# A change to a kernel

A Trainium2 kernel in raw Bass. Each change is traced through the code before it is run; then its result is given, and at the end why.

## The inputs

From the reference program:

~~~python
D_MODEL = 1024
BATCH = 1
SEQ = 1024
DEPTH = 1
CHUNK = 64
N_META = 16
D_CONV = D_MODEL
CONV_W = 3
N_FOX_HEADS = 16
FOX_HEAD_DIM = 64
D_ATT = N_FOX_HEADS * FOX_HEAD_DIM
N_GROUPS = 4
EXPERTS_PER_GROUP = 8
N_EXPERTS = N_GROUPS * EXPERTS_PER_GROUP
TOP_K_IN_GROUP = 2
D_EXPERT = 512
Q_BLOCK = 128
MOE_BLOCK = 128
EPS = 1e-6
SPLIT_SIZES = (D_CONV, D_CONV, D_CONV, D_ATT, D_ATT, D_ATT, N_FOX_HEADS, D_MODEL, D_MODEL)
IN_COLS = sum(SPLIT_SIZES)
kernel_name = "hybrid_conv_fox_hiermoe_block"
_drawn_inputs = setup_inputs
def setup_inputs(seed: int = 0) -> dict:
    key = jax.random.key(seed)
    ks = jax.random.split(key, 24)
    nrm = lambda k, shape, s: jax.random.normal(k, shape, jnp.float32) * s
    Dm = D_MODEL
    return {
        "x": nrm(ks[0], (BATCH, SEQ, Dm), 1.0),
        "meta_tokens": nrm(ks[1], (N_META, Dm), 1.0),
        "norm1_g": 1.0 + nrm(ks[2], (DEPTH, Dm), 0.02),
        "w_in": nrm(ks[3], (DEPTH, Dm, IN_COLS), Dm ** -0.5),
        "b_forget": jax.random.uniform(ks[4], (DEPTH, N_FOX_HEADS), jnp.float32, 1.0, 4.0),
        "conv_w": nrm(ks[5], (DEPTH, CONV_W, D_CONV), CONV_W ** -0.5),
        "w_conv_out": nrm(ks[6], (DEPTH, D_CONV, Dm), D_CONV ** -0.5),
        "q_norm_g": 1.0 + nrm(ks[7], (DEPTH, FOX_HEAD_DIM), 0.02),
        "k_norm_g": 1.0 + nrm(ks[8], (DEPTH, FOX_HEAD_DIM), 0.02),
        "w_att_out": nrm(ks[9], (DEPTH, D_ATT, Dm), D_ATT ** -0.5),
        "w_merge_out": nrm(ks[10], (DEPTH, Dm, Dm), Dm ** -0.5),
        "norm2_g": 1.0 + nrm(ks[11], (DEPTH, Dm), 0.02),
        "w_router_group": nrm(ks[12], (DEPTH, Dm, N_GROUPS), Dm ** -0.5),
        "b_router_group": nrm(ks[13], (DEPTH, N_GROUPS), 0.01),
        "w_router_expert": nrm(ks[14], (DEPTH, Dm, N_EXPERTS), Dm ** -0.5),
        "b_router_expert": nrm(ks[15], (DEPTH, N_EXPERTS), 0.01),
        "w_exp_gate": nrm(ks[16], (DEPTH, N_EXPERTS, Dm, D_EXPERT), Dm ** -0.5),
        "w_exp_up": nrm(ks[17], (DEPTH, N_EXPERTS, Dm, D_EXPERT), Dm ** -0.5),
        "w_exp_down": nrm(ks[18], (DEPTH, N_EXPERTS, D_EXPERT, Dm), D_EXPERT ** -0.5),
    }
def setup_inputs(seed=0):
    import zlib
    import numpy as np
    out = dict(_drawn_inputs(seed))
    spreads = {}
    factors = {'q_norm_g': 5.332, 'k_norm_g': 6.167, 'b_router_group': 5.889, 'b_router_expert': 4.175}
    for name, (base, spread) in spreads.items():
        noise = np.random.default_rng([zlib.crc32(name.encode()), seed]).standard_normal(out[name].shape)
        drawn = base * np.exp(spread * noise) if base else spread * noise
        out[name] = __import__('jax').numpy.asarray(drawn.astype(out[name].dtype))
    for name, factor in factors.items():
        out[name] = (out[name] * factor).astype(out[name].dtype)
    return out
~~~

## The kernel

This version passes the check below. Parts that the changes do not touch are left out, as marked.

~~~python
from contextlib import ExitStack
import concourse.bass as bass
from concourse import mybir
F32 = mybir.dt.float32
F32R = mybir.dt.float32r
BF16 = mybir.dt.bfloat16
I32 = mybir.dt.int32
ALU = mybir.AluOpType
ACT = mybir.ActivationFunctionType
AX = mybir.AxisListType
P = 128
BANK = 512
D = 1024
KT = D // P
SEQ = 1024
NB = SEQ // P
META = 16
L = SEQ + META
H, HD = 16, 64
NG, EPG = 4, 8
NE = NG * EPG
# ... lines 22 to 24 left out
SLOTS = 2 * SEQ
XROWS = SLOTS + P
MAXBLK = SLOTS // P + NE - 1
# ... lines 28 to 33 left out
        self.base = (nc.sbuf_base + 63) // 64 * 64
        self.size = nc.sbuf_top - self.base
    def at(self, name, offset, shape, dtype=F32):
        n = 4
        for s in shape[1:]:
            n *= s
        if dtype == BF16:
            n //= 2
        assert offset + n <= self.size, (name, offset + n, self.size)
        return self.nc.alloc_sbuf_tensor_at(name, shape, dtype, offset=self.base + offset)
def f32(ap):
    return ap.bitcast(F32)
def gate(eng, sem, value, passed):
    eng.wait_ge(sem, value)
    eng.sem_inc(passed, 1)
# ... lines 49 to 52 left out
def norm1(nc, mem, sem, ctx, io, hT):
    h_hi, h_lo = hT
    base = 66560
    x_sb = [mem.at(f"n1_x{i}", base + 4096 * i, [P, D]) for i in range(2)]
    xn = [mem.at(f"n1_xn{i}", base + 8192 + 4096 * i, [P, D]) for i in range(2)]
    g_b = mem.at("n1_g", base + 16384, [P, D])
    sq = mem.at("n1_sq", base + 20480, [P, D])
    stat = mem.at("n1_stat", base + 24576, [P, 8])
    epsc = io["eps"]
    ident = io["ident"]
    pT = [ctx.enter_context(nc.psum_tensor(f"n1_T{i}", [P, KT, P], F32)) for i in range(2)]
    x_in = [sem(f"n1_x_in{i}") for i in range(2)]
    g_in, consts = sem("n1_g_in"), sem("n1_consts")
    squared, rms, recip, xn_done, turned, hi_done, lo_done = (
        sem("n1_" + s) for s in ("squared", "rms", "recip", "xn_done", "turned", "hi", "lo"))
    x_blocks = io["x"].rearrange("b (t p) d -> (b t) p d", p=P)
# ... lines 69 to 72 left out
    with nc.Block() as block:
# ... lines 74 to 97 left out
        def _(act):
            def front(n, s):
                r = rows(n)
                act.wait_ge(x_in[s], 16 * ((n + 2 - s) // 2) if isinstance(n, int) else 8 * (n - s) + 16)
                act.activation(sq[0:r, :], x_sb[s][0:r, :], ACT.Square,
                               accum_out=stat[0:r, s:s + 1]).then_inc(squared, 1)
# ... lines 104 to 107 left out
            def back(n, s):
                r = rows(n)
                act.wait_ge(turned, n + 3)
                act.activation(h_hi[:, :, hcols(n, r)], pT[s][:, :, 0:r], ACT.Copy).then_inc(hi_done, 1)
# ... lines 112 to 124 left out
        def _(dve):
            dve.sem_inc(xn_done, 2)
            dve.sem_inc(recip, 2)
            dve.sem_inc(lo_done, 2)
            def front(n, s):
                r = rows(n)
                dve.wait_ge(rms, n + 1)
                dve.reciprocal(stat[0:r, 4 + s:5 + s], stat[0:r, 2 + s:3 + s]).then_inc(recip, 1)
                dve.wait_ge(recip, n + 3)
                dve.wait_ge(turned, n + 1)
                dve.scalar_tensor_tensor(out=xn[s][0:r, :], in0=x_sb[s][0:r, :],
                                         scalar=stat[0:r, 4 + s:5 + s], in1=g_b[0:r, :],
                                         op0=ALU.mult, op1=ALU.mult).then_inc(xn_done, 1)
# ... lines 138 to 155 left out
        def _(pe):
            pe.sem_inc(turned, 2)
            pe.wait_ge(consts, 3)
            def turn(n, s):
                r = rows(n)
                pe.wait_ge(xn_done, n + 3)
# ... lines 162 to 164 left out
                last.then_inc(turned, 1)
# ... lines 166 to 171 left out
class WeightUnits:
    def __init__(self, mem, sem, name, base, slots):
# ... lines 174 to 180 left out
        self.hi_done, self.lo_done, self.used, self.passed = (
            sem(f"{name}_{s}") for s in ("whi", "wlo", "wused", "passed"))
# ... lines 183 to 195 left out
        last = None
# ... lines 197 to 202 left out
def conv_merge(nc, mem, sem, ctx, io, hT, cT):
    h_hi, h_lo = hT
    conv_hi_sb, conv_lo_sb = cT
    base = 132096
# ... lines 207 to 228 left out
    y0_done, y1_done, conv_hi, conv_lo, fchain, f_out, stored = (
        sem("cm_" + s) for s in ("y0", "y1", "conv_hi", "conv_lo", "fchain", "f_out", "stored"))
    sgb_done, part_done, part_stored, sgb_stored, passed, part_free, sgb_free = (
        sem("cm_" + s) for s in ("sgb", "part", "part_stored", "sgb_stored", "pool_passed", "part_free", "sgb_free"))
    w_in, w_conv = io["w_in"][0], io["w_conv_out"][0]
    with nc.Block() as block:
# ... lines 235 to 249 left out
        def _(pool):
            pool.wait_ge(fchain, 10)
            one_rows = ones[0:H, :].bitcast(F32R)
            for r, c in enumerate((c_hi, c_lo)):
                pool.dma_start(io["qb"][:, HD + r, :], c[:, 0:SEQ]).then_inc(stored, 16)
                pool.dma_start(io["qb"][:, HD + 2 + r, :], one_rows[:, 0:SEQ]).then_inc(stored, 16)
                pool.dma_start(io["kb"][:, HD + r, :], one_rows).then_inc(stored, 16)
            for r, c in enumerate((fa, fx)):
                c = c[:].bitcast(F32R)
                pool.dma_start(io["kb"][:, HD + 2 + r, 0:META], c[:, SEQ:L]).then_inc(stored, 16)
                pool.dma_start(io["kb"][:, HD + 2 + r, META:L], c[:, 0:SEQ]).then_inc(stored, 16)
            with pool.Fori(0, KT) as m:
                gate(pool, part_done, m + 2, passed)
                pool.dma_start(io["part"][bass.ds(m, 1)].rearrange("a p t -> p (a t)"), part[:]).then_inc(part_stored, 16)
                gate(pool, sgb_done, m + 2, passed)
                pool.dma_start(io["sgb"][bass.ds(m, 1)].rearrange("a p t -> p (a t)"), sgb[:]).then_inc(sgb_stored, 16)
# ... lines 266 to 269 left out
            pool.wait_ge(stored, 160)
        @block.scalar
        def _(act):
# ... lines 273 to 283 left out
            with act.Fori(0, KT) as m:
# ... lines 285 to 291 left out
                act.activation(y0[:], z[:, 0:SEQ], ACT.Copy,
                               scale=cw[:, bass.ds(m, 1), 0]).then_inc(y0_done, 1)
                ring.split_hi(act, 3 * m + 4, 1, m + 1)
                act.wait_ge(evac[2], m + 2)
                act.activation(conv_hi_sb[:, bass.ds(m, 1), :], cv[:], ACT.Copy).then_inc(conv_hi, 1)
# ... lines 297 to 404 left out
def qkv(nc, mem, sem, ctx, io, hT):
    h_hi, h_lo = hT
    HPC = BANK // HD
    CT = BANK // P
    base = 66560
# ... lines 410 to 413 left out
    t_hi = mem.at("qk_thi", base, [P, 2, CT, L], F32R)
    t_lo = mem.at("qk_tlo", base + 33280, [P, 2, CT, L], F32R)
# ... lines 416 to 418 left out
    sq = mem.at("qk_sq", base + 12288, [P, BANK])
# ... lines 420 to 423 left out
    ident = io["ident"]
    mm = [ctx.enter_context(nc.psum_tensor(f"qk_mm{i}", [P, BANK], F32)) for i in range(3)]
    pT = [ctx.enter_context(nc.psum_tensor(f"qk_T{i}", [P, CT, P], F32)) for i in range(3)]
# ... lines 427 to 429 left out
    (whi, wlo, w_used, sp_passed, pool_passed, mm_done, sq_done, summed, rms_done,
     rstd_done, freed, turned, t_hi_done, evac, gains_in, gains, stored, v_done, pe_passed) = (sem("qk_" + n) for n in names)
# ... lines 432 to 434 left out
    PASSES = dict(q=(0, 0, NB), k=(2, 2 * NB, NB + 1), v=(4, 2 * NB + 2 * (NB + 1), NB + 1))
# ... lines 436 to 440 left out
        first = t * P if gcol == 2 else META + t * P if t < NB else 0
        return tile[:, bass.ds(c, 1), :, first:first + rows(t)].rearrange("p a ct t -> p (a ct) t")
    with nc.Block() as block:
# ... lines 444 to 458 left out
        def _(pool):
# ... lines 460 to 464 left out
            pool.affine_select(out=eye[:], in_=eye[:], compare_op=ALU.not_equal, fill=1.0, base=0,
                               pattern=[[-1, P]], channel_multiplier=1)
            pool.affine_select(out=mask[:], in_=mask[:], compare_op=ALU.is_ge, fill=NEG, base=0,
                               pattern=[[-1, P]], channel_multiplier=1)
            pool.affine_select(out=maskT[:], in_=maskT[:], compare_op=ALU.is_ge, fill=NEG, base=0,
                               pattern=[[1, P]], channel_multiplier=-1)
            pool.affine_select(out=sel[:], in_=sel[:], compare_op=ALU.is_ge, fill=0.0, base=-MROW,
                               pattern=[[-2, NB]], channel_multiplier=1).then_inc(masks, 1)
            pool.wait_ge(masks, 5)
            pool.affine_select(out=sel[:], in_=sel[:], compare_op=ALU.is_ge, fill=0.0, base=MROW + 1,
                               pattern=[[2, NB]], channel_multiplier=-1)
            for name in ("q", "k"):
                n0, g0, blocks = PASSES[name]
                width = SEQ if name == "q" else L
                with pool.Fori(0, 2) as c:
# ... lines 480 to 482 left out
                    for part, row, tile in places:
                        heads = io[part][:, row:row + HD, :].rearrange("(c ct h) d t -> h c d ct t", c=2, h=2)
                        for h in range(2):
                            pool.dma_start(heads[h, bass.ds(c, 1)].rearrange("a d ct t -> (a d) ct t"),
                                           tile[h * HD:(h + 1) * HD, bass.ds(c, 1), :, 0:width]
                                           .rearrange("p a ct t -> p (a ct) t")).then_inc(stored, 16)
                    if name == "q":
                        pool.wait_ge(stored, 96 * c + 96)
                        pool.sem_inc(t_free, 1)
            pool.wait_ge(stored, 320)
# ... lines 493 to 517 left out
        def _(act):
            def front(g, t):
# ... lines 520 to 522 left out
                act.activation(sq[0:r, :], mm[t % 3][0:r, :], ACT.Square).then_inc(sq_done, 1)
# ... lines 524 to 526 left out
            def back(g, t, c, gcol):
                act.wait_ge(turned, g + (t + 3))
# ... lines 529 to 532 left out
            for gcol, name in ((2, "q"), (1, "k")):
                n0, g0, blocks = PASSES[name]
# ... lines 535 to 546 left out
            n0, g0, blocks = PASSES["v"]
# ... lines 548 to 558 left out
        def _(dve):
# ... lines 560 to 565 left out
            def norm(g, t):
# ... lines 567 to 573 left out
                dve.wait_ge(turned, g + (t + 1))
# ... lines 575 to 585 left out
            for gcol, name in ((2, "q"), (1, "k")):
                n0, g0, blocks = PASSES[name]
# ... lines 588 to 599 left out
        def _(pe):
            pe.sem_inc(w_used, 7)
            pe.sem_inc(turned, 2)
# ... lines 603 to 620 left out
            def turn(g, t):
# ... lines 622 to 629 left out
                last.then_inc(turned, 1)
            for name in ("q", "k"):
                n0, g0, blocks = PASSES[name]
# ... lines 633 to 639 left out
            n0, g0, blocks = PASSES["v"]
# ... lines 641 to 643 left out
def attention(nc, mem, sem, ctx, io, aT):
# ... lines 645 to 648 left out
    base = 65536
    tiles = {}
    for name, rows, cols in (("qa", P, SEQ), ("qb", MROW + MR, SEQ), ("ka", P, L), ("kb", MROW + MR, L)):
# ... lines 652 to 667 left out
    zero = mem.at("at_zero", base + 1408, [P, L])
    ident = io["ident"]
# ... lines 670 to 677 left out
    (consts, rows_done, s_done, max_done, chain, nt_done, m_turned, m_done, st_done,
     exp_done, pv_done, o_done, inverted, divided, o_hi, o_lo, sp_passed, pool_passed, pe_passed) = (sem("at_" + n) for n in names)
# ... lines 680 to 696 left out
        first = max(0, kb - QB * c) if kb < NB else 0
        return slice(P * first, BANK), (META if kb == NB else P), (0 if kb == NB else META + P * kb)
    def at(hp, par, n=0):
        return 2 * NBL * hp + (NBL * par + n)
# ... lines 701 to 704 left out
        first = 2 * (n - FIRST_PIECES)
# ... lines 706 to 713 left out
        head(0, 0, first=True)
# ... lines 715 to 720 left out
    with nc.Block() as block:
        @block.sync
        def _(sp):
            with sp.Fori(0, H // 2) as hp:
                for par in range(2):
                    gate(sp, pv_done, at(hp, par - 1) + CREDIT, sp_passed)
                    v = io["v"][:, bass.ds(hp * P + par * HD, HD)]
                    cols = slice(par * HD, (par + 1) * HD)
                    sp.dma_start(v_sb[par][:, 0:NB, cols], v[0:SEQ].rearrange("(b p) d -> p b d", p=P))\
                      .then_inc(v_in[par], 16)
                    sp.dma_start(v_sb[par][0:META, NB, cols], v[SEQ:L]).then_inc(v_in[par], 16)
# ... lines 732 to 748 left out
        def _(act):
# ... lines 750 to 755 left out
            def exp(hp, par, n):
                c, kb = BLOCKS[n]
                cols, r, _ = geometry(c, kb)
# ... lines 759 to 787 left out
        def _(dve):
            dve.sem_inc(o_lo, 2)
            dve.memset(zero[:], 0.0).then_inc(consts, 1)
# ... lines 791 to 819 left out
            def invert(hp, c, quarter):
                if quarter == 0:
                    dve.wait_ge(o_done, 8 * hp + (2 * c + 6))
                cols = slice(quarter * P, (quarter + 1) * P)
                dve.reciprocal(sums[c][:, cols], sums[c][:, cols]).then_inc(inverted, 1)
# ... lines 825 to 859 left out
        def _(pe):
# ... lines 861 to 877 left out
            def scores(hp, par, n):
                c, kb = BLOCKS[n]
                cols, r, a = geometry(c, kb)
# ... lines 881 to 894 left out
            def values(hp, par, n):
                c, kb = BLOCKS[n]
                cols, r, _ = geometry(c, kb)
# ... lines 898 to 907 left out
            def turn(hp, par):
                pe.wait_ge(nt_done, 2 * hp + (par + 1))
                pe.sem_inc(pe_passed, 1)
                pe.transpose(pm[0:MROW + MR, 0:P], nt[:], ident[:]).then_inc(m_turned, 1)
# ... lines 912 to 929 left out
def merge(nc, mem, sem, ctx, io, aT, mT):
    m_hi, m_lo = mT
    base = 65536
# ... lines 933 to 940 left out
    read, merged_done, hi_done, lo_done = (sem("mg_" + s) for s in ("read", "merged_done", "hi", "lo"))
    halves = [slice(0, BANK), slice(BANK, SEQ)]
    with nc.Block() as block:
        @block.sync
        def _(sp):
            with sp.Fori(0, KT // 2) as i:
                for u in range(2):
                    m = 2 * i + u
                    ring.load(sp, io["w_att_out"][0][:, bass.ds(m * P, P)], m, u)
                    gate(sp, merged_done, m + 1, ring.passed)
                    for dst, src in ((part[u], io["part"]), (sgb[u], io["sgb"])):
                        sp.dma_start(dst[:], src[bass.ds(m, 1)].rearrange("a p t -> p (a t)"))\
                          .then_inc(tiles_in[u], 16)
        @block.scalar
        def _(act):
            def merged_hi(m):
                act.wait_ge(merged_done, m + 3)
                act.activation(m_hi[:, bass.ds(m, 1), :], merged[:].unsqueeze(1), ACT.Copy).then_inc(hi_done, 1)
            ring.split_hi(act, 0, 0, 0)
            with act.Fori(0, KT // 2 - 1) as i:
# ... lines 961 to 967 left out
        def _(dve):
            dve.sem_inc(ring.lo_done, 2)
            dve.sem_inc(merged_done, 2)
            def merged_lo(m, u, use):
# ... lines 972 to 977 left out
                dve.tensor_tensor(m_lo[:, bass.ds(m, 1), :], merged[:].unsqueeze(1),
                                  f32(m_hi[:, bass.ds(m, 1), :]), ALU.subtract).then_inc(lo_done, 1)
            ring.split_lo(dve, 0, 0)
            with dve.Fori(0, KT // 2 - 1) as i:
# ... lines 982 to 988 left out
        def _(pe):
            pe.sem_inc(ring.used, 2)
            with pe.Fori(0, KT // 2) as i:
                for u in range(2):
# ... lines 993 to 1006 stand in the diff
    sq = mem.at("rs_sq", base + 20480, [P, D])
    base += 24576
    wr = mem.at("rs_wr", base, [P, KT, NR])
    wr_hi = mem.at("rs_wrhi", base + 1152, [P, KT, NR], F32R)
    wr_lo = mem.at("rs_wrlo", base + 2304, [P, KT, NR], F32R)
    br = mem.at("rs_br", base + 3456, [P, NR])
    stat = mem.at("rs_stat", base + 3648, [P, 8])
    ident = io["ident"]
    py = [ctx.enter_context(nc.psum_tensor(f"rs_y{i}", [P, D], F32)) for i in range(2)]
# ... lines 1016 to 1024 stand in the diff
    w_o = io["w_merge_out"][0].rearrange("(k p) c -> p k c", p=P)
    with nc.Block() as block:
        @block.sync
        def _(sp):
            for q in range(4):
# ... lines 1030 to 1032 left out
                if q == 0:
                    sp.dma_start(wr[:, :, 0:NG], io["w_router_group"][0].rearrange("(k p) c -> p k c", p=P)).then_inc(consts_in, 16)
                    sp.dma_start(wr[:, :, NG:NR], io["w_router_expert"][0].rearrange("(k p) c -> p k c", p=P)).then_inc(consts_in, 16)
                    sp.dma_start(br[:, 0:NG], io["b_router_group"].partition_broadcast(P)).then_inc(consts_in, 16)
                    sp.dma_start(br[:, NG:NR], io["b_router_expert"].partition_broadcast(P)).then_inc(consts_in, 16)
# ... lines 1038 to 1054 stand in the diff
                if k % 2 == 0:
                    act.wait_ge(raw_in, 8 * k + 16)
                act.activation(w_hi[:, k, :], raw[:, k % 2, :], ACT.Copy).then_inc(whi, 1)
            act.wait_ge(consts_in, 80)
# ... lines 1059 to 1065 stand in the diff
            def back(t):
                act.wait_ge(turned, t + 1)
                if t:
                    act.wait_ge(logits_mm, t)
                act.activation(t_hi[:], pT[:], ACT.Copy).then_inc(thi_done, 1)
# ... lines 1071 to 1076 left out
        def _(dve):
# ... lines 1078 to 1080 left out
            dve.wait_ge(wrhi_done, 1)
            dve.tensor_tensor(wr_lo[:], wr[:], f32(wr_hi[:]), ALU.subtract).then_inc(wrlo_done, 1)
            def front(t):
                dve.wait_ge(y_done, t + 1)
# ... lines 1085 to 1096 stand in the diff
                dve.tensor_tensor(t_lo[:], pT[:], f32(t_hi[:]), ALU.subtract).then_inc(tlo_done, 1)
                dve.wait_ge(logits_mm, t + 1)
                dve.tensor_tensor(logits[:, t, :], pl[:, 0:NR], br[:], ALU.add).then_inc(logits_done, 1)
            front(0)
# ... lines 1101 to 1105 left out
        def _(pe):
            def product(t):
                for k in range(KT):
                    if t == 0:
                        pe.wait_ge(wlo, k + 1)
                    elif k == 0 and t >= 2:
                        pe.wait_ge(x2_done, 2 * t - 2)
                    for c in range(2):
                        cols = slice(c * BANK, (c + 1) * BANK)
                        rows = slice(t * P, (t + 1) * P)
                        last = split3(pe, py[t % 2][:, cols], m_hi[:, k, rows], m_lo[:, k, rows],
                                      w_hi[:, k, cols], w_lo[:, k, cols], k == 0, k == KT - 1)
                last.then_inc(y_done, 1)
            def route(t):
                pe.wait_ge(xn_done, t + 1)
# ... lines 1121 to 1127 stand in the diff
                if t:
                    pe.wait_ge(logits_done, t)
                else:
                    pe.wait_ge(wrlo_done, 1)
                for k in range(KT):
                    last = split3(pe, pl[:, 0:NR], t_hi[:, k, :], t_lo[:, k, :], wr_hi[:, k, :], wr_lo[:, k, :],
                                  k == 0, k == KT - 1)
                last.then_inc(logits_mm, 1)
            product(0)
            for t in range(1, NB):
                product(t)
                if t >= 2:
                    score(t - 2)
                route(t - 1)
# ... lines 1142 to 1148 stand in the diff
        t = mem.at("rt_" + name, offset[0], [P, *shape], dtype)
        n = 4
        for d in shape:
            n *= d
        offset[0] += (n + 31) // 32 * 32
        return t
    jrev4, jrev32, j32 = tile("jrev4", NB, NG), tile("jrev32", NB, NE), tile("j32", NE)
    step128 = tile("step128", NB, NE)
    before, pidx, pidx128 = tile("before", P), tile("pidx", 1), tile("pidx128", 1)
    iot = tile("iot", NB, NE, dtype=I32)
    iot4, iotj, iot8, iotp = (tile("iot4", NB, NG, dtype=I32), tile("iotj", NE, dtype=I32),
                              tile("iot8", NB, NE, dtype=I32), tile("iotp", 1, dtype=I32))
    gmax, gsum, gsel = tile("gmax", NB), tile("gsum", NB), tile("gsel", NB)
    d4, e4, oh4, c4 = (tile(n, NB, NG) for n in ("d4", "e4", "oh4", "c4"))
    lem, lem2, d32, c32, oh1, oh2, both = (tile(n, NB, NE) for n in ("lem", "lem2", "d32", "c32", "oh1", "oh2", "both"))
    m1, m2, dm, em, sel, w1 = (tile(n, NB) for n in ("m1", "m2", "dm", "em", "sel", "w1"))
    tot, pos, hit = tile("tot", NB, NE), tile("pos", NB, NE), tile("hit", NB, NE)
# ... lines 1166 to 1172 stand in the diff
    names = ("chain", "consts", "iotas", "d4_done", "e4_done", "dm_done", "em_done", "both_done", "ranked", "tab_done",
             "tab_stored", "tab_in", "zeroed")
    (chain, consts, iotas, d4_done, e4_done, dm_done, em_done, both_done, ranked, tab_done,
     tab_stored, tab_in, zeroed) = (sem("rt_" + n) for n in names)
    lg, le = logits[:, :, 0:NG], logits[:, :, NG:NG + NE]
    def wide(ap, n):
        return ap.unsqueeze(2).to_broadcast([P, ap.shape[1], n])
    with nc.Block() as block:
# ... lines 1181 to 1191 stand in the diff
        def _(pool):
            pool.iota(iot[:], pattern=[[0, NB], [-1, NE]], base=NE, channel_multiplier=0).then_inc(iotas, 1)
            pool.iota(iot4[:], pattern=[[0, NB], [-1, NG]], base=NG, channel_multiplier=0).then_inc(iotas, 1)
# ... lines 1195 to 1201 stand in the diff
                               pattern=[[1, P]], channel_multiplier=-1).then_inc(iotas, 1)
        @block.scalar
        def _(act):
# ... lines 1205 to 1209 left out
        def _(dve):
# ... lines 1211 to 1215 left out
            dve.wait_ge(iotas, 7)
# ... lines 1217 to 1247 left out
            link(dve.reciprocal(weights[:, 0, :], w1[:]))
            link(dve.tensor_tensor(weights[:, 1, :], weights[:, 0, :], em[:], ALU.mult))
# ... lines 1250 to 1263 left out
            link(dve.tensor_copy(dest[:], destf[:]))
# ... lines 1265 to 1284 left out
        @block.tensor
        def _(pe):
            pe.wait_ge(both_done, 1)
# ... lines 1288 to 1299 stand in the diff
    x_sb = mem.at("ex_x", base, [P, D])
    y_sb = mem.at("ex_y", base + 4096, [P, D])
    h_hi = mem.at("ex_hhi", base + 8192, [P, KE, P], F32R)
# ... lines 1303 to 1305 left out
    ident = io["ident"]
    p_gate, p_up = (ctx.enter_context(nc.psum_tensor("ex_p" + n, [P, DE], F32)) for n in ("gate", "up"))
    p_y = ctx.enter_context(nc.psum_tensor("ex_py", [P, D], F32))
    p_xT = ctx.enter_context(nc.psum_tensor("ex_pxT", [P, KT, P], F32))
    p_hT = ctx.enter_context(nc.psum_tensor("ex_phT", [P, KE, P], F32))
# ... lines 1311 to 1320 stand in the diff
    def order(unit, b, last=False):
        if unit != DOWN and isinstance(b, int) and b == 0:
            return 2 * unit
        return 6 * b + (4 if last else (-2, 0, 8)[unit])
    def entry(eng, b, column, most):
        at = slice(4 * b + column, 4 * b + column + 1) if isinstance(b, int) else bass.ds(4 * b + column, 1)
        return eng.value_load(table[0:1, at], min_val=0, max_val=most)
    def move_rows(eng, b, dma):
        n = entry(eng, b, 3, P)
        with eng.If(n < 65):
            dma(64)
        with eng.Else():
            with eng.If(n < 81):
                dma(80)
            with eng.Else():
                with eng.If(n < 97):
                    dma(96)
                with eng.Else():
                    dma(P)
    def blocks(eng):
        return eng.value_load(table[0:1, 2:3], min_val=SLOTS // P - 2, max_val=MAXBLK - 2) + 2
# ... lines 1342 to 1352 stand in the diff
                        before = order(unit, 0) if isinstance(b, int) and b == 1 else order(unit, b - 1)
                        gate(sp, wlo, before + s + 1, passed)
                    w = io[("w_exp_gate", "w_exp_up", "w_exp_down")[unit]][0][bass.ds(e, 1)]
                    w = w.rearrange("o (s k p) c -> s p (o k) c", s=2, p=P)[s]
                    dst = raw[2 * unit + s][:].rearrange("p (k c) -> p k c", c=D if unit == DOWN else DE)
                    sp.dma_start(dst, w).then_inc(raw_in[2 * unit + s], 16)
            n = blocks(sp)
            e = entry(sp, 0, 0, NE - 1)
            load(GATE, 0, e)
            load(UP, 0, e)
            load(DOWN, 0, e)
# ... lines 1364 to 1399 stand in the diff
                done = products[unit][1]
                for s in range(2):
                    act.wait_ge(raw_in[2 * unit + s], 16 * b + 16)
# ... lines 1403 to 1406 left out
            def x_split(b):
                act.wait_ge(x_turned, b + 1)
                act.activation(x_hi[:], p_xT[:], ACT.Copy).then_inc(xhi_done, 1)
            def y_out(b):
                act.wait_ge(down_done, b + 1)
                act.wait_ge(y_free, b + 1)
                act.activation(y_sb[:, 0:BANK], p_y[:, 0:BANK], ACT.Copy).then_inc(y0_done, 1)
# ... lines 1414 to 1418 left out
            n = blocks(act)
# ... lines 1420 to 1424 left out
            def step(b, first=False):
                split(GATE, b)
                if not first:
                    y_out(b - 2)
                split(UP, b)
                act.wait_ge(h_turned, b)
                act.activation(h_hi[:], p_hT[:], ACT.Copy).then_inc(hhi_done, 1)
                silu(b)
                split(DOWN, b - 1, first)
                x_split(b + 1)
            step(1, first=True)
            with act.Fori(2, n) as b:
                step(b)
# ... lines 1438 to 1443 left out
        def _(dve):
            def split(unit, b, last=False):
                for s in range(2):
                    dve.wait_ge(whi, order(unit, b, last) + (s + 1))
                    cols = slice(s * HALF, (s + 1) * HALF)
# ... lines 1449 to 1462 left out
            def y_out(b):
                dve.wait_ge(down_done, b + 1)
                dve.wait_ge(y_free, b + 1)
                dve.tensor_copy(y_sb[:, BANK:D], p_y[:, BANK:D]).then_inc(y1_done, 1)
            n = blocks(dve)
            dve.memset(x_sb[:], 0.0).then_inc(x_clear, 1)
# ... lines 1469 to 1472 left out
            def step(b, first=False):
                hidden(b - 1, first)
                split(GATE, b)
                if not first:
                    y_out(b - 2)
                split(UP, b)
                h_split(b - 1)
                split(DOWN, b - 1)
                x_split(b + 1)
# ... lines 1482 to 1490 left out
        def _(pe):
            def product(unit, b, x, outs, final=False):
                kt = KE if unit == DOWN else KT
                for k in range(kt):
                    if k % (kt // 2) == 0:
                        pe.wait_ge(wlo, order(unit, b, final) + (2 * k // kt + 1))
                    for i, out in enumerate(outs):
                        cols = slice((k * len(outs) + i) * BANK, (k * len(outs) + i + 1) * BANK)
# ... lines 1499 to 1501 left out
            def turn_x(b):
                pe.wait_ge(x_in, 16 * b + 16)
# ... lines 1504 to 1507 left out
                last.then_inc(x_turned, 1)
# ... lines 1509 to 1529 left out
            def step(b, first=False):
                gate_product(b)
                turn_h(b - 1)
                product(UP, b, (x_hi, x_lo), [p_up[:]])
                turn_x(b + 1)
                down_product(b - 1, first)
            step(1, first=True)
            with pe.Fori(2, n) as b:
                step(b)
            turn_h(n - 1)
            down_product(n - 1, final=True)
def combine(nc, mem, sem, ctx, io, dest, weights, x2):
    y = [mem.at(f"cb_y{c}", 32768 * c, [P, NB, D]) for c in range(2)]
    half_done, done, out_stored = (sem("cb_" + n) for n in ("half", "done", "out_stored"))
    y_in = [sem(f"cb_y_in{b}") for b in range(NB)]
    with nc.Block() as block:
        @block.sync
        def _(sp):
            for b in range(NB):
                sp.wait_ge(done, b + 1)
                sp.dma_start(io["out"][0][b * P:(b + 1) * P, :], x2[:, b, :]).then_inc(out_stored, 16)
            sp.wait_ge(out_stored, 16 * NB)
        @block.gpsimd
        def _(pool):
            for b in range(NB):
                for c in range(2):
                    pool.indirect_dma_start(y[c][:, b, :], None, io["ys"][0:SLOTS, :],
                                            bass.IndirectOffsetOnAxis(ap=dest[:, c, b:b + 1], axis=0)).then_inc(y_in[b], 16)
        @block.vector
        def _(dve):
            for b in range(NB):
                dve.wait_ge(y_in[b], 32)
                dve.scalar_tensor_tensor(out=x2[:, b, :], in0=y[0][:, b, :], scalar=weights[:, 0, b:b + 1],
                                         in1=x2[:, b, :], op0=ALU.mult, op1=ALU.add).then_inc(half_done, 1)
                dve.wait_ge(half_done, b + 1)
                dve.scalar_tensor_tensor(out=x2[:, b, :], in0=y[1][:, b, :], scalar=weights[:, 1, b:b + 1],
                                         in1=x2[:, b, :], op0=ALU.mult, op1=ALU.add).then_inc(done, 1)
def program(nc, io, upto=99):
    mem = Memory(nc)
# ... lines 1569 to 1575 stand in the diff
    with ExitStack() as ctx:
        retired = ExitStack()
        first = []
        def sem(name):
            return ctx.enter_context(nc.semaphore(name))
        def early_sem(name):
            if name.endswith("stored"):
                return sem(name)
            first.append(retired.enter_context(nc.semaphore(name)))
            return first[-1]
        io["ident"] = mem.at("ident", mem.size - 512, [P, P])
# ... lines 1587 to 1613 left out
            return
        m_hi = mem.at("m_hi", 142336, [P, KT, SEQ], F32R)
        m_lo = mem.at("m_lo", 175104, [P, KT, SEQ], F32R)
        with ExitStack() as c:
# ... lines 1618 to 1640 stand in the diff
            combine(nc, mem, sem, c, io, dest, weights, x2)
_INS = ['x', 'meta_tokens', 'norm1_g', 'w_in', 'b_forget', 'conv_w', 'w_conv_out', 'q_norm_g', 'k_norm_g',
        'w_att_out', 'w_merge_out', 'norm2_g', 'w_router_group', 'b_router_group', 'w_router_expert',
        'b_router_expert', 'w_exp_gate', 'w_exp_up', 'w_exp_down']
def kernel(**inputs):
# ... lines 1646 to 1650 left out
    arrays, io = {}, {}
    for name in _INS:
        a = _np.ascontiguousarray(inputs[name])
        arrays[f"in_{name}_dram"] = a
        io[name] = nc.dram_tensor(f"in_{name}_dram", a.shape, _mybir.dt.from_np(a.dtype), kind="ExternalInput").ap()
    io["out"] = nc.dram_tensor("out_0_dram", (1, 1024, 1024), F32, kind="ExternalOutput").ap()
# ... lines 1657 to 1659 left out
~~~

## The check

Each version is built for the chip and then run in the instruction-level simulator with its race detector on. The run must end, and the outputs must be finite and agree with the reference within bounds. A version can fail by a data race, a semaphore race, a deadlock, NaN or inf, wrong values, a read of memory that it has not written, or a refusal by the build. The simulator fills memory that was never written with NaN and refuses most reads of bytes that still belong to an earlier tile.

## Change 1, to the kernel above

~~~diff
--- before.py
+++ after.py
@@ -993,14 +993,14 @@
                     m = 2 * i + u
                     pe.wait_ge(merged_done, m + 1)
                     ring.product(pe, m, u, aT, [out[u][:, c] for c in halves], halves)
-def residual(nc, mem, sem, ctx, io, mT, x2n, logits, retired):
+def residual(nc, mem, sem, ctx, io, mT, x2, logits, retired):
     m_hi, m_lo = mT
     NR = NG + NE
     raw = mem.at("rs_raw", 0, [P, KT // 4, D])
     w_hi = mem.at("rs_whi", 8192, [P, KT, D], F32R)
     w_lo = mem.at("rs_wlo", 40960, [P, KT, D], F32R)
     base = 106496
-    x_sb = [mem.at(f"rs_x{i}", base + 4096 * i, [P, D]) for i in range(2)]
+    xn = [mem.at(f"rs_xn{i}", base + 4096 * i, [P, D]) for i in range(2)]
     g_b = mem.at("rs_g", base + 8192, [P, D])
     t_hi = mem.at("rs_thi", base + 12288, [P, KT, P], F32R)
     t_lo = mem.at("rs_tlo", base + 16384, [P, KT, P], F32R)
@@ -1016,9 +1016,9 @@
     pT = ctx.enter_context(nc.psum_tensor("rs_T", [P, KT, P], F32))
     pl = ctx.enter_context(nc.psum_tensor("rs_l", [P, BANK], F32))
     names = ("raw_in", "consts_in", "whi", "wlo", "y_done", "x2_done", "squared", "rms", "recip", "xn_done",
-             "turned", "t_hi", "t_lo", "logits_mm", "logits_done", "x2_stored", "wr_hi", "wr_lo")
+             "turned", "t_hi", "t_lo", "logits_mm", "logits_done", "xn_stored", "wr_hi", "wr_lo")
     (raw_in, consts_in, whi, wlo, y_done, x2_done, squared, rms, recip, xn_done,
-     turned, thi_done, tlo_done, logits_mm, logits_done, x2_stored, wrhi_done, wrlo_done) = (
+     turned, thi_done, tlo_done, logits_mm, logits_done, xn_stored, wrhi_done, wrlo_done) = (
         sem("rs_" + n) for n in names)
     x_in = [sem(f"rs_x_in{i}") for i in range(2)]
     x_blocks = io["x"].rearrange("b (t p) d -> (b t) p d", p=P)
@@ -1038,17 +1038,16 @@
                     sp.dma_start(g_b[:], io["norm2_g"].partition_broadcast(P)).then_inc(consts_in, 16)
             for t in range(NB):
                 if t >= 2:
-                    sp.wait_ge(x2_stored, 16 * (t - 1))
-                    sp.wait_ge(xn_done, t - 1)
-                sp.dma_start(x_sb[t % 2][:], x_blocks[t]).then_inc(x_in[t % 2], 16)
+                    sp.wait_ge(x2_done, 2 * t - 2)
+                sp.dma_start(x2[:, t, :], x_blocks[t]).then_inc(x_in[t % 2], 16)
         @block.gpsimd
         def _(pool):
             for s in retired:
                 pool.sem_clear(s)
             for t in range(NB):
-                pool.wait_ge(x2_done, 2 * t + 2)
-                pool.dma_start(io["x2"][t * P:(t + 1) * P, :], x_sb[t % 2][:]).then_inc(x2_stored, 16)
-                pool.wait_ge(x2_stored, 16 * t + 16)
+                pool.wait_ge(xn_done, t + 1)
+                pool.dma_start(io["xn"][t * P:(t + 1) * P, :], xn[t % 2][:]).then_inc(xn_stored, 16)
+                pool.wait_ge(xn_stored, 16 * t + 16)
         @block.scalar
         def _(act):
             for k in range(KT):
@@ -1059,7 +1058,7 @@
             act.activation(wr_hi[:], wr[:], ACT.Copy).then_inc(wrhi_done, 1)
             def front(t):
                 act.wait_ge(x2_done, 2 * t + 2)
-                act.activation(sq[:], x_sb[t % 2][:], ACT.Square, accum_out=stat[:, 0:1]).then_inc(squared, 1)
+                act.activation(sq[:], x2[:, t, :], ACT.Square, accum_out=stat[:, 0:1]).then_inc(squared, 1)
                 act.wait_ge(squared, t + 1)
                 act.activation(stat[:, 2:3], stat[:, 0:1], ACT.Sqrt, scale=1.0 / D,
                                bias=io["eps"][:]).then_inc(rms, 1)
@@ -1085,12 +1084,15 @@
                 dve.wait_ge(x_in[t % 2], 16 * (t // 2) + 16)
                 for c in range(2):
                     cols = slice(c * BANK, (c + 1) * BANK)
-                    dve.tensor_tensor(x_sb[t % 2][:, cols], py[t % 2][:, cols], x_sb[t % 2][:, cols],
+                    dve.tensor_tensor(x2[:, t, cols], py[t % 2][:, cols], x2[:, t, cols],
                                       ALU.add).then_inc(x2_done, 1)
                 dve.wait_ge(rms, t + 1)
                 dve.reciprocal(stat[:, 4:5], stat[:, 2:3]).then_inc(recip, 1)
                 dve.wait_ge(recip, t + 1)
-                dve.scalar_tensor_tensor(out=x2n[:, t, :], in0=x_sb[t % 2][:], scalar=stat[:, 4:5], in1=g_b[:],
+                if t >= 2:
+                    dve.wait_ge(turned, t - 1)
+                    dve.wait_ge(xn_stored, 16 * (t - 1))
+                dve.scalar_tensor_tensor(out=xn[t % 2][:], in0=x2[:, t, :], scalar=stat[:, 4:5], in1=g_b[:],
                                          op0=ALU.mult, op1=ALU.mult).then_inc(xn_done, 1)
             def back(t):
                 dve.wait_ge(thi_done, t + 1)
@@ -1121,7 +1123,7 @@
                 if t:
                     pe.wait_ge(tlo_done, t)
                 for k in range(KT):
-                    last = pe.transpose(pT[:, k, :], x2n[:, t, k * P:(k + 1) * P], ident[:])
+                    last = pe.transpose(pT[:, k, :], xn[t % 2][:, k * P:(k + 1) * P], ident[:])
                 last.then_inc(turned, 1)
             def score(t):
                 pe.wait_ge(tlo_done, t + 1)
@@ -1142,7 +1144,7 @@
             score(NB - 2)
             route(NB - 1)
             score(NB - 1)
-def route(nc, mem, sem, ctx, io, logits, dest, weights, table):
+def route(nc, mem, sem, ctx, io, logits, dest, weights, table, ids):
     W = 2 ** 100
     offset = [0]
     def tile(name, *shape, dtype=F32):
@@ -1166,7 +1168,7 @@
     pre = tile("pre", NB + 1, NE)
     inc, start, nblk, bend, bst, lo, ind, rowv = (tile(n, NE) for n in ("inc", "start", "nblk", "bend", "bst", "lo", "ind", "rowv"))
     destf, tabf, tabi = tile("destf", 2, NB), tile("tabf", 4), tile("tabi", 4, dtype=I32)
-    zero = tile("zero", D)
+    zero = tile("zero", 1, dtype=I32)
     ones = io["onesp"]
     p_rank = ctx.enter_context(nc.psum_tensor("rt_rank", [P, BANK], F32))
     p_tot = ctx.enter_context(nc.psum_tensor("rt_tot", [P, BANK], F32))
@@ -1181,11 +1183,11 @@
         @block.sync
         def _(sp):
             sp.wait_ge(iotas, 7)
-            sp.dma_start(io["xs"][SLOTS:XROWS, :], zero[:]).then_inc(zeroed, 16)
+            sp.dma_start(io["tokens"][SLOTS:XROWS, :], zero[:]).then_inc(zeroed, 16)
             sp.wait_ge(tab_done, 1)
             sp.dma_start(io["tab"], tabi[:]).then_inc(tab_stored, 16)
             sp.wait_ge(tab_stored, 16)
-            sp.dma_start(table[:], io["tab"].rearrange("(o p) c -> o (p c)", o=1)).then_inc(tab_in, 16)
+            sp.dma_start(table[:], io["tab"][0:MAXBLK + 1, :].rearrange("(o p) c -> o (p c)", o=1)).then_inc(tab_in, 16)
             sp.wait_ge(tab_in, 16)
             sp.wait_ge(zeroed, 16)
         @block.gpsimd
@@ -1195,7 +1197,8 @@
             pool.iota(iotj[:], pattern=[[1, NE]], base=0, channel_multiplier=0).then_inc(iotas, 1)
             pool.iota(iot8[:], pattern=[[P, NB], [0, NE]], base=0, channel_multiplier=0).then_inc(iotas, 1)
             pool.iota(iotp[:], pattern=[[0, 1]], base=0, channel_multiplier=1).then_inc(iotas, 1)
-            pool.memset(zero[:], 0.0).then_inc(iotas, 1)
+            pool.memset(zero[:], 0).then_inc(iotas, 1)
+            pool.iota(ids[:], pattern=[[P, NB]], base=0, channel_multiplier=1)
             pool.memset(before[:], 1.0).then_inc(consts, 1)
             pool.wait_ge(consts, 1)
             pool.affine_select(out=before[:], in_=before[:], compare_op=ALU.is_gt, fill=0.0, base=0,
@@ -1288,12 +1291,13 @@
             rhs = both[:].rearrange("p b e -> p (b e)")
             pe.matmul(p_rank[:, 0:NB * NE], before[:], rhs, start=True, stop=True)
             pe.matmul(p_tot[:, 0:NB * NE], ones[:, 0:P], rhs, start=True, stop=True).then_inc(ranked, 1)
-def experts(nc, mem, sem, ctx, io, x2n, dest, table, x2):
+def experts(nc, mem, sem, ctx, io, dest, table, ids):
     HALF = KT // 2 * DE
     raw = [mem.at(f"ex_raw{i}", 4 * HALF * i, [P, HALF]) for i in range(6)]
     unit_at = [49152, *(106496 + 16384 * i for i in range(5))]
     w_hi = [mem.at(f"ex_whi{i}", unit_at[i], [P, 2 * HALF], F32R) for i in range(3)]
     w_lo = [mem.at(f"ex_wlo{i}", unit_at[3 + i], [P, 2 * HALF], F32R) for i in range(3)]
+    slot_token = mem.at("ex_slot_token", 204800, [P, 1], I32)
     x_hi = mem.at("ex_xhi", 65536, [P, KT, P], F32R)
     x_lo = mem.at("ex_xlo", 69632, [P, KT, P], F32R)
     base = 106496 + 16384 * 5
@@ -1311,10 +1315,10 @@
     raw_in = [sem(f"ex_raw_in{i}") for i in range(6)]
     names = ("x_in", "whi", "wlo", "gate_done", "up_done", "down_done", "x_turned", "x_hi", "x_lo", "silu_done",
              "h_done", "h_turned", "h_hi", "h_lo", "y0_done", "y1_done", "stored", "y_free", "passed", "pool_passed",
-             "scattered", "x2_in", "x_clear")
+             "scattered", "token_in", "x_clear")
     (x_in, whi, wlo, gate_done, up_done, down_done, x_turned, xhi_done, xlo_done, silu_done,
      h_done, h_turned, hhi_done, hlo_done, y0_done, y1_done, stored, y_free, passed, pool_passed,
-     scattered, x2_in, x_clear) = (
+     scattered, token_in, x_clear) = (
         sem("ex_" + n) for n in names)
     GATE, UP, DOWN = 0, 1, 2
     products = ((GATE, gate_done), (UP, up_done), (DOWN, down_done))
@@ -1342,11 +1346,6 @@
     with nc.Block() as block:
         @block.sync
         def _(sp):
-            def load_x(b):
-                row = entry(sp, b, 1, SLOTS)
-                if not (isinstance(b, int) and b == 0):
-                    gate(sp, x_turned, b, passed)
-                move_rows(sp, b, lambda n: sp.dma_start(x_sb[0:n, :], io["xs"][bass.ds(row, n), :]).then_inc(x_in, 16))
             def load(unit, b, e):
                 for s in range(2):
                     if not (isinstance(b, int) and b == 0):
@@ -1364,36 +1363,46 @@
             e = entry(sp, 1, 0, NE - 1)
             load(GATE, 1, e)
             load(UP, 1, e)
-            sp.wait_ge(x_clear, 1)
-            sp.wait_ge(scattered, 16 * 2 * NB)
-            for b in range(3):
-                load_x(b)
-            def step(b):
+            with sp.Fori(2, n) as b:
                 e = entry(sp, b, 0, NE - 1)
                 load(GATE, b, e)
                 load(UP, b, e)
-                load_x(b + 1)
                 load(DOWN, b - 1, entry(sp, b - 1, 0, NE - 1))
-            with sp.Fori(2, n) as b:
-                step(b)
             load(DOWN, n - 1, entry(sp, n - 1, 0, NE - 1))
-            sp.dma_start(x2[:], io["x2"].rearrange("(b p) d -> p b d", p=P)).then_inc(x2_in, 16)
-            sp.wait_ge(x2_in, 16)
         @block.gpsimd
         def _(pool):
-            for b in range(NB):
+            for t in range(NB):
                 for c in range(2):
-                    pool.indirect_dma_start(io["xs"], bass.IndirectOffsetOnAxis(ap=dest[:, c, b:b + 1], axis=0),
-                                            x2n[:, b, :], None).then_inc(scattered, 16)
+                    pool.indirect_dma_start(io["tokens"], bass.IndirectOffsetOnAxis(ap=dest[:, c, t:t + 1], axis=0),
+                                            ids[:, t:t + 1], None).then_inc(scattered, 16)
             pool.sem_inc(y_free, 1)
-            n = blocks(pool)
-            with pool.Fori(0, n) as b:
+            pool.wait_ge(scattered, 16 * 2 * NB)
+            pool.wait_ge(x_clear, 1)
+            def load_x(b):
+                first = entry(pool, b, 1, SLOTS)
+                if not (isinstance(b, int) and b == 0):
+                    gate(pool, x_turned, b, pool_passed)
+                pool.dma_start(slot_token[:], io["tokens"][bass.ds(first, P), :]).then_inc(token_in, 16)
+                pool.wait_ge(token_in, 16 * b + 16)
+                move_rows(pool, b, lambda n: pool.indirect_dma_start(
+                    x_sb[0:n, :], None, io["xn"],
+                    bass.IndirectOffsetOnAxis(ap=slot_token[0:n, :], axis=0)).then_inc(x_in, 16))
+            def store_y(b):
                 row = entry(pool, b, 1, SLOTS)
                 gate(pool, y0_done, b + 1, pool_passed)
                 gate(pool, y1_done, b + 1, pool_passed)
-                move_rows(pool, b, lambda n: pool.dma_start(io["ys"][bass.ds(row, n), :], y_sb[0:n, :]).then_inc(stored, 16))
+                move_rows(pool, b, lambda n: pool.dma_start(io["ys"][bass.ds(row, n), :], y_sb[0:n, :])
+                          .then_inc(stored, 16))
                 pool.wait_ge(stored, 16 * b + 16)
                 pool.sem_inc(y_free, 1)
+            n = blocks(pool)
+            for b in range(3):
+                load_x(b)
+            with pool.Fori(2, n) as b:
+                load_x(b + 1)
+                store_y(b - 2)
+            store_y(n - 2)
+            store_y(n - 1)
         @block.scalar
         def _(act):
             def split(unit, b, first=False):
@@ -1569,7 +1578,8 @@
     for name, rows, cols in (("qa", P, SEQ), ("qb", HD + 4, SEQ), ("ka", HD, L), ("kb", HD + 4, L)):
         io[name] = nc.dram_tensor(name + "_scratch", [H, rows, cols], F32R).ap()
     scratch = dict(v=[L, D], part=[KT, P, SEQ], sgb=[KT, P, SEQ],
-                   x2=[SEQ, D], xs=[XROWS, D], ys=[XROWS, D])
+                   xn=[SEQ, D], ys=[XROWS, D])
+    io["tokens"] = nc.dram_tensor("tokens_scratch", [XROWS, 1], I32).ap()
     io["tab"] = nc.dram_tensor("tab_scratch", [P, 4], I32).ap()
     for name, shape in scratch.items():
         io[name] = nc.dram_tensor(name + "_scratch", shape, F32).ap()
@@ -1618,23 +1628,23 @@
             merge(nc, mem, sem, c, io, (a_hi, a_lo), (m_hi, m_lo))
         if upto < 5:
             return
-        x2n = mem.at("x2n", 73728, [P, NB, D])
+        x2 = mem.at("x2", 73728, [P, NB, D])
         logits = mem.at("logits", 140800, [P, NB, NG + NE])
         with ExitStack() as c:
-            residual(nc, mem, sem, c, io, (m_hi, m_lo), x2n, logits, first)
+            residual(nc, mem, sem, c, io, (m_hi, m_lo), x2, logits, first)
         retired.close()
         if upto < 6:
             return
         dest = mem.at("dest", 207872, [P, 2, NB], I32)
         weights = mem.at("weights", 207936, [P, 2, NB])
-        table = mem.at("table", 205824, [1, 4 * P], I32)
+        table = mem.at("table", 205824, [1, 4 * (MAXBLK + 1)], I32)
+        ids = mem.at("ids", 207872 - 4 * NB, [P, NB], I32)
         with ExitStack() as c:
-            route(nc, mem, sem, c, io, logits, dest, weights, table)
+            route(nc, mem, sem, c, io, logits, dest, weights, table, ids)
         if upto < 7:
             return
-        x2 = mem.at("x2", 73728, [P, NB, D])
         with ExitStack() as c:
-            experts(nc, mem, sem, c, io, x2n, dest, table, x2)
+            experts(nc, mem, sem, c, io, dest, table, ids)
         if upto < 8:
             return
         with ExitStack() as c:
~~~

### Trace

1. Hunks in order.
- `residual` signature and tiles: `x2` comes in instead of `x2n`; `x_sb[2]` becomes `xn[2]` at the same bytes (106496, 4096 each).
- Semaphore `x2_stored` becomes `xn_stored`.
- SP loads x straight into `x2[:, t, :]`; Pool stores `xn[t % 2]` to `io["xn"]`.
- ACT squares `x2[:, t, :]`.
- DVE adds into `x2`, gains two waits for t >= 2, and writes `xn[t % 2]`; PE transposes `xn[t % 2]`.
- `route`: takes `ids`; `zero` becomes [P,1] I32 and goes to `tokens[SLOTS:XROWS]`; `table` reads `tab[0:MAXBLK + 1]`; an iota fills `ids`.
- `experts`: adds `slot_token` at 204800; `x2_in` becomes `token_in`; SP loses `load_x` and the x2 reload; Pool scatters ids, then interleaves `load_x` and `store_y`.
- `program`: scratch `xn` and `tokens` replace `x2` and `xs`; `x2` is resident at 73728; `table` shrinks; `ids` sits at 207840.

2. SBUF layout. `x2` is 8·1024·4 = 32768 bytes, 73728 to 106496. In `residual`, `w_lo` ends at 40960+32768 = 73728 and `xn` begins at 106496, so nothing overlaps. In `experts`, six raw tiles of 8192 end at 49152; `w_hi[0]` covers 49152-65536; `x_hi` and `x_lo` end at 73728; the other units begin at 106496 and end at 188416. No printed `experts` tile enters x2. `combine` uses 0-65536 for y. The `route` tiles start at 0 and shrink by the smaller `zero`; their list is mostly tiles of 1 KiB or less, well below 73728. x2 survives to `combine`.

3. Small tiles. `h_hi` starts at 196608 and takes 2048. Three lines after it are left out; their placement is not visible. `slot_token` takes 204800-204804. `MAXBLK` is 16+31 = 47, so `table` has 192 words, 205824-206592. `ids` takes 207840-207872, ending exactly at `dest`. `weights` starts at 207936. The printed ranges are disjoint.

4. Table index. In the last Pool trip b = n-1, `load_x(b + 1)` reads block n, and n can be 47. Column 3 gives 4·47+3 = 191, the last word. Does row n hold a legal value? The removed SP `load_x(b + 1)` read the same row with the same limits, and the values are produced by unchanged lines. `tokens[bass.ds(first, P)]` with first at most 2048 ends at 2176 = `XROWS`.

5. `residual` x loads. Can a later x DMA satisfy an earlier wait on the shared `x_in[t % 2]`? DMA 2 is issued after `sp.wait_ge(x2_done, 2)`. Both halves of t = 0 follow DVE's wait for 16 on `x_in[0]`. At t = 7 the wait is 12, which covers t = 5. One DMA per semaphore is in flight. The x2 rows are distinct, so the removed `x2_stored` and `xn_done` waits on SP are no longer needed to protect the old two-slot buffer.

6. `xn` slots. At t = 2 DVE rewrites slot 0. PE's read is closed by `dve.wait_ge(turned, t - 1)`, value 1, which is route(0). The store read is closed by `dve.wait_ge(xn_stored, 16 * (t - 1))`, value 16. Pool waits for each full store before the next, so these 16 cannot come partly from store 1. At t = 7 the values are 6 and 96, tile 5, the same slot. PE reads only after `xn_done` t+1.

7. Do the new DVE waits deadlock? front(t) already needs `y_done` t+1, hence product(t). PE issues route(t-2) before product(t): the loop at t-1 ends with `route(t - 1)`, which is tile t-2. The Trainium skill states that matmuls start and complete in program order, so `turned` has already reached t-1 there. `xn_stored` depends only on `xn_done`, x already produced. No cycle arises. DVE's own read of x2 follows `rms`, which ACT raises after `x2_done` 2t+2.

8. `route`. `iotas` must reach 7: five iotas, the memset of `zero`, and the closing `affine_select`. The new `ids` iota adds none, so 7 stands. Is `ids` finished before the scatter? It is followed on Pool by `memset(before[:], 1.0).then_inc(consts, 1)` and `pool.wait_ge(consts, 1)`. The Trainium skill states that a Pool instruction completes only when all eight cores signal, and that each core runs its own queue in order. That wait therefore covers the iota too. Values are 128t+p, matching `x_blocks[t]` row p and `io["xn"][t * P:...]`. `zero` is I32 and so is `tokens`; no casting DMA goes out on SP.

9. Token initialization. The scatter writes 16 sets of 128 slots through the same `dest` that placed xs rows. Slots 2048-2175 are zeroed in `route`, and SP waits `zeroed`. Pool waits `scattered` 256 before reading any token. A short final block finds either a following valid id or zero, so gather indices stay within 0..1023. Surplus ys rows are overwritten by later ordered stores, or lie beyond SLOTS.

10. `slot_token` and `x_sb` reuse. load_x(0) waits `token_in` 16, then gathers; `x_clear` came before it. load_x(1) gates on `x_turned` 1; turn_x(0) waits `x_in` 16, so the first gather has finished with both `slot_token` and `x_sb`. Middle trip b = 5: load_x(6) gates on 6 and then waits `token_in` 112. Each DMA is the only one in flight on its semaphore. The indirect DMA is issued from Pool, which is where the Trainium skill puts indirect transfers.

11. Could putting loads and stores on one queue stall them? Trip b = 2: load_x(3) needs turn_x(2), in PE step 1; store_y(0) needs y_out(0), in step 2, with the initial `y_free` 1. Trip b = 3: load_x(4) needs turn_x(3) in PE step 2, whose UP split follows y_out(0), already allowed. Generally load_x(b+1) needs PE step b-1, which follows y_out(b-3), needing `y_free` b-2: the initial 1 plus stores 0..b-4, all issued by trip b-2. At b = n-1, load_x(n) feeds turn_x(n) in the last PE step. After the loop `y_free` is n-1, what y_out(n-2) needs; store_y(n-2) then frees y_out(n-1). The prologues of PE and ACT are left out; the old SP also issued loads 0-2 in sequence, under the same `x_turned` gates, with no store needed before them.

12. Removed waits in SP: `x_clear` and `scattered` moved to Pool ahead of the first load. `x2_in` goes with its DMA. SP's last weight loads are consumed through `raw_in`. Stores keep `wait_ge(stored, 16 * b + 16)`, so ys writes stay in order and complete before `combine`.

13. Builder risk: indirect gathers inside `If` branches and more value loads on Pool. The operands are plain [n,1] I32 offsets and static row counts; no printed line forbids them.

14. No fault followed through. The riskiest new access is Pool's rewrite of `slot_token` while a gather may use it; `gate(pool, x_turned, b, pool_passed)` closes it. The remaining doubt is the unseen layout and prologue lines. The forecast is a pass.

Verdict before the run: it passes the check (chance of passing: 80 in 100).

### Result

The version passed the check.

## Why change 1 passed

A near version read memory that it had not written, or went out of bounds:

~~~text
RuntimeError: Attempt to read data for sbuf tensor ids_6952 (id: 125) accessed memory that's potentially conflicting with
  - table_6951 (line 43, 
~~~

From that version to this one:

~~~diff
--- before.py
+++ after.py
@@ -1188,5 +1188,5 @@
             sp.dma_start(io["tab"], tabi[:]).then_inc(tab_stored, 16)
             sp.wait_ge(tab_stored, 16)
-            sp.dma_start(table[:], io["tab"].rearrange("(o p) c -> o (p c)", o=1)).then_inc(tab_in, 16)
+            sp.dma_start(table[:], io["tab"][0:MAXBLK + 1, :].rearrange("(o p) c -> o (p c)", o=1)).then_inc(tab_in, 16)
             sp.wait_ge(tab_in, 16)
             sp.wait_ge(zeroed, 16)
@@ -1638,5 +1638,5 @@
         dest = mem.at("dest", 207872, [P, 2, NB], I32)
         weights = mem.at("weights", 207936, [P, 2, NB])
-        table = mem.at("table", 205824, [1, 4 * P], I32)
+        table = mem.at("table", 205824, [1, 4 * (MAXBLK + 1)], I32)
         ids = mem.at("ids", 207872 - 4 * NB, [P, NB], I32)
         with ExitStack() as c:
~~~

The place most easily broken is the new `ids` tile, squeezed in below `dest`. `ids` takes 4·8 = 32 bytes per partition, 207840 to 207872. `table` starts at 205824, and with `[1, 4 * (MAXBLK + 1)]` it has 4·48 = 192 words, or 768 bytes, and ends at 206592.

In the near version `table` was `[1, 4 * P]`: 512 words, 2048 bytes, ending at 207872. On partition 0 its words 504 to 511 were the bytes of `ids`. The `table` DMA filled all 512 words, while the Pool iota fills `ids`, which the scatter reads in `experts`. The message names exactly these two tensors, on a read of `ids`. The two differing lines shrink the tile and cut the load to `io["tab"][0:MAXBLK + 1, :]`, so load and tile agree.

The shorter table still suffices. `blocks` returns at most 47, so `load_x(b + 1)` reads row 47 at most, and column 3 of it is word 191, the last one. In the kernel before the change the full-size table also ended at 207872, but no `ids` stood there.

The deciding rule, that live tiles may not share bytes, comes from the message and from the offsets in the code. What the near version would do on a chip was not run.

The trace in hindsight. The forecast was right. Step 3 decided it: it placed `table` at 205824-206592 and `ids` at 207840-207872, which recounts correctly. Step 4 showed that the cut table still holds word 191. Step 3 left `experts` tiles after `h_hi` unseen, step 11 left the prologues of PE and ACT unseen, and step 13 rested on no printed line forbidding indirect gathers inside `If`. Step 2 did not total the `route` tiles. The pass settles these doubts for the build and the simulator, not for the chip.

To carry over. When a change puts a new tile at a hand-written offset, compute the byte end of the tile below it from its full declared shape. If that tile is cut to make room, check that its load is cut alike and that the largest runtime index still falls inside.
